# A change to a kernel

A Trainium2 kernel in Tile. Each change is traced through the code before it is run; then its result is given, and at the end why.

## The inputs

From the reference program:

~~~python
D_MODEL = 1024
BATCH = 1
SEQ = 1024
DEPTH = 1
N_MEM = 256
MIX_WIDTH = D_MODEL
POOL_WIDTH = MIX_WIDTH // 2
POOL_GROUPS = 4
POOL_GROUP_DIM = POOL_WIDTH // POOL_GROUPS
POOL_WINDOWS = (2, 4, 8, 16)
GLA_VALUE_WIDTH = MIX_WIDTH - POOL_WIDTH
GLA_KEY_WIDTH = GLA_VALUE_WIDTH // 2
GLA_HEADS = 4
GLA_DK = GLA_KEY_WIDTH // GLA_HEADS
GLA_DV = GLA_VALUE_WIDTH // GLA_HEADS
GLA_GATE_RANK = 16
GLA_GATE_NORMALIZER = 16.0
GLA_CHUNK = 64
OFF_Q = POOL_WIDTH
OFF_K = OFF_Q + GLA_KEY_WIDTH
OFF_V = OFF_K + GLA_KEY_WIDTH
OFF_G = OFF_V + GLA_VALUE_WIDTH
OFF_R = OFF_G + GLA_GATE_RANK
IN_PROJ_WIDTH = OFF_R + GLA_VALUE_WIDTH
XATTN_HEADS = 4
XATTN_HEAD_DIM = D_MODEL // XATTN_HEADS
D_FF = 2816
CONV_WIDTH = 3
EPS = 1e-6
kernel_name = 'hybrid_pool_gla_memxattn_convffn'
_drawn_inputs = setup_inputs
def setup_inputs(seed: int = 0) -> dict:
    key = jax.random.key(seed)
    ks = jax.random.split(key, 24)
    f32 = jnp.float32
    L = DEPTH
    def nrm(k, shape, scale):
        return jax.random.normal(k, shape, f32) * scale
    def gain(k, shape):
        return 1.0 + 0.05 * jax.random.normal(k, shape, f32)
    return {
        'x': jax.random.normal(ks[0], (BATCH, SEQ, D_MODEL), f32),
        'mem': jax.random.normal(ks[1], (BATCH, N_MEM, D_MODEL), f32),
        'norm_mix_w': gain(ks[2], (L, D_MODEL)),
        'w_in': nrm(ks[3], (L, D_MODEL, IN_PROJ_WIDTH), D_MODEL ** -0.5),
        'pool_w': nrm(ks[4], (L, POOL_GROUPS, POOL_GROUP_DIM, POOL_GROUP_DIM), POOL_GROUP_DIM ** -0.5),
        'pool_scale': 0.5 + 0.05 * jax.random.normal(ks[5], (L, POOL_WIDTH), f32),
        'gk_w2': nrm(ks[6], (L, GLA_GATE_RANK, GLA_KEY_WIDTH), GLA_GATE_RANK ** -0.5),
        'gk_b': nrm(ks[7], (L, GLA_KEY_WIDTH), 0.1),
        'gla_norm_w': gain(ks[8], (L, GLA_DV)),
        'w_out': nrm(ks[9], (L, MIX_WIDTH, D_MODEL), MIX_WIDTH ** -0.5),
        'norm_xattn_w': gain(ks[10], (L, D_MODEL)),
        'norm_mem_w': gain(ks[11], (L, D_MODEL)),
        'xattn_wq': nrm(ks[12], (L, D_MODEL, D_MODEL), D_MODEL ** -0.5),
        'xattn_wkv': nrm(ks[13], (L, D_MODEL, 2 * D_MODEL), D_MODEL ** -0.5),
        'xattn_wo': nrm(ks[14], (L, D_MODEL, D_MODEL), D_MODEL ** -0.5),
        'norm_ffn_w': gain(ks[15], (L, D_MODEL)),
        'ffn_w_up': nrm(ks[16], (L, D_MODEL, 2 * D_FF), D_MODEL ** -0.5),
        'ffn_conv_w': nrm(ks[17], (L, CONV_WIDTH, 2 * D_FF), CONV_WIDTH ** -0.5),
        'ffn_conv_b': nrm(ks[18], (L, 2 * D_FF), 0.01),
        'ffn_w_down': nrm(ks[19], (L, D_FF, D_MODEL), D_FF ** -0.5),
        'norm_final_w': gain(ks[20], (D_MODEL,)),
    }
def setup_inputs(seed=0):
    import zlib
    import numpy as np
    out = dict(_drawn_inputs(seed))
    spreads = {}
    factors = {'gk_b': 3.033,
     'norm_xattn_w': 8.0,
     'norm_mem_w': 7.453,
     'ffn_conv_b': 48.639,
     'norm_ffn_w': 8.0}
    for name, (base, spread) in spreads.items():
        noise = np.random.default_rng([zlib.crc32(name.encode()), seed]).standard_normal(out[name].shape)
        drawn = base * np.exp(spread * noise) if base else spread * noise
        out[name] = __import__('jax').numpy.asarray(drawn.astype(out[name].dtype))
    for name, factor in factors.items():
        out[name] = (out[name] * factor).astype(out[name].dtype)
    return out
~~~

## The kernel

This version passes the check below.

~~~python
from contextlib import ExitStack
import concourse.bass as bass
import concourse.tile as tile
from concourse import mybir
from concourse.masks import make_identity
from concourse._compat import with_exitstack
F32 = mybir.dt.float32
F32R = mybir.dt.float32r
AF = mybir.ActivationFunctionType
ALU = mybir.AluOpType
AX = mybir.AxisListType
PSUM = bass.MemoryType.PSUM
P = 128
T = 1024
D = 1024
KT = D // P
TB = 512
NB = T // TB
M = 256
DFF = 2816
NF = DFF // P
EPS = 1e-6
WINDOWS = (2, 4, 8, 16)
HALO = 16
HK = KT // 2
OFF_Q, OFF_K, OFF_V, OFF_R = 512, 768, 1024, 1552
class Pair:
    def __init__(self, hi, lo):
        self.hi, self.lo = hi, lo
    def __getitem__(self, idx):
        return Pair(self.hi[idx], self.lo[idx])
@with_exitstack
def hybrid_layer(ctx: ExitStack, tc: tile.TileContext, x, mem, w_in, pool_w, gk_w2, gk_b, w_out, norm_xattn_w,
                 wq, wkv, wo, norm_ffn_w, w_up, w_down, norm_final_w, xT, memT, vecs, out):
    nc = tc.nc
    const = ctx.enter_context(tc.tile_pool(name="const", bufs=1))
    big = ctx.enter_context(tc.tile_pool(name="big", bufs=40))
    wts = ctx.enter_context(tc.tile_pool(name="wts", bufs=4))
    tmp = ctx.enter_context(tc.tile_pool(name="tmp", bufs=6))
    small = ctx.enter_context(tc.tile_pool(name="small", bufs=8))
    first = ExitStack()
    mixc = first.enter_context(tc.tile_pool(name="mixc", bufs=1))
    psA = ctx.enter_context(tc.tile_pool(name="psA", bufs=5, space=PSUM))
    psB = ctx.enter_context(tc.tile_pool(name="psB", bufs=3, space=PSUM))
    pin = tc.keep_in_program_order
    uid = [0]
    turn = [0]
    def nm(s):
        uid[0] += 1
        return f"{s}{uid[0]}"
    def f4(*shape):
        return big.tile([P, *shape], F32, tag="big", name=nm("f"))
    def r4(*shape):
        return big.tile([P, *shape], F32R, tag="big", name=nm("r"))
    def t2(n=528):
        return tmp.tile([P, n], F32, tag="tmp", name=nm("t"))
    def sc(n):
        return small.tile([P, n], F32, tag="small", name=nm("s"))
    def bankA():
        return psA.tile([P, 512], F32, tag="psA", name=nm("pa"))
    def bankB():
        return psB.tile([P, 512], F32, tag="psB", name=nm("pb"))
    def bankU():
        turn[0] += 1
        return (bankA if turn[0] % 8 in (0, 1, 5, 6, 7) else bankB)()
    def mm3(ps, l, r, start, stop):
        nc.tensor.matmul(ps, l.hi, r.hi, start=start, stop=False)
        nc.tensor.matmul(ps, l.hi, r.lo, start=False, stop=False)
        nc.tensor.matmul(ps, l.lo, r.hi, start=False, stop=stop)
    def split(dst, src, scale=None):
        if scale is None:
            nc.scalar.activation(dst.hi, src, AF.Copy)
            nc.vector.tensor_tensor(dst.lo, src, dst.hi.bitcast(F32), ALU.subtract)
        else:
            nc.scalar.activation(dst.hi, src, AF.Copy, scale=scale)
            nc.vector.scalar_tensor_tensor(dst.lo, src, scale, dst.hi.bitcast(F32), ALU.mult, ALU.subtract)
    def cols(src, c0):
        return chunk((src[:, c0:c0 + P].rearrange("(k p) c -> p k c", p=P), KT, P))
    def rows(src, k0, nk, c0, n, roomy=False):
        return chunk((src[k0 * P:(k0 + nk) * P, c0:c0 + n].rearrange("(k p) c -> p k c", p=P), nk, n), roomy)
    def wunit(src, a, b, roomy=False):
        if roomy:
            t = r4(2, a, b)
            w = Pair(t[:, 0], t[:, 1])
        else:
            w = Pair(wts.tile([P, a, b], F32R, tag="whi", name=nm("wh")),
                     wts.tile([P, a, b], F32R, tag="wlo", name=nm("wl")))
        ia = nc.scalar.activation(w.hi, src, AF.Copy)
        ib = nc.vector.tensor_tensor(w.lo, src, w.hi.bitcast(F32), ALU.subtract)
        if starting:
            pin(ia)
            pin(ib)
        return w
    def chunk(spec, lasting=False):
        src, a, b, roomy = *spec, early[0]
        raw = []
        def issue():
            if not raw:
                raw.append(f4(a, b) if roomy else wts.tile([P, a, b], F32, tag="wraw", bufs=2, name=nm("wr")))
                dma(raw[0], src)
        if roomy:
            issues.append(issue)
        def unit(half):
            issue()
            return wunit(raw[0][:, half * (a // 2):(half + 1) * (a // 2), :], a // 2, b, lasting)
        return [lambda: unit(0), lambda: unit(1)]
    early, issues = [False], []
    class Stream:
        AHEAD = 2
        def __init__(self):
            self.make, self.units, self.pos = [], [], 0
        def load(self, upto):
            while len(self.units) < min(upto, len(self.make)):
                self.units.append(self.make[len(self.units)]())
        def take(self, ahead=AHEAD):
            self.load(self.pos + 1 + ahead)
            w, self.units[self.pos] = self.units[self.pos], None
            self.pos += 1
            return w
    ws = Stream()
    starting, pinned = [True], [True]
    class Job:
        def __init__(self, specs, gen):
            self.specs, self.gen, self.done, self.open, self.limit = specs, gen, False, False, None
    plan = []
    def job(specs, gen):
        j = Job(specs, gen)
        for c in specs:
            ws.make.extend(c)
        plan.append(j)
        return j
    def step():
        if not plan or not plan[0].open:
            return None
        j = plan[0]
        if j.limit is not None:
            if j.limit == 0:
                return None
            j.limit -= 1
        if not hasattr(j.gen, "__next__"):
            j.gen = j.gen()
        for cost in j.gen:
            return cost
        j.done = True
        plan.pop(0)
        return 0.0
    def fill(us):
        while us > 0:
            c = step()
            if c is None:
                return
            us -= c
    def finish(j):
        while not j.done:
            plan[0].open, plan[0].limit = True, None
            step()
    def weave(chain):
        for us in chain:
            fill(us)
    def proj_feat(ps, h, n=TB):
        for k in range(KT):
            if k % 4 == 0:
                w = ws.take()
            mm3(ps, w[:, k % 4, :], h.k(k), k == 0, k == KT - 1)
            yield n * 3 / 2400
    def proj_tok(banks, feat, nk, step_k, n):
        for kc in range(0, nk, step_k // 2):
            w = ws.take()
            for i, ps in enumerate(banks):
                for kk in range(step_k // 2):
                    a = feat.k(kc + kk)
                    mm3(ps, a[:, i * P:(i + 1) * P], w[:, kk, :], kc + kk == 0, kc + kk == nk - 1)
                    yield n * 3 / 2400
    class Feat:
        def __init__(self, n, nk=KT):
            self.per = 1024 // n
            self.hi = [r4(self.per, n) for _ in range(nk // self.per)]
            self.lo = [r4(self.per, n) for _ in range(nk // self.per)]
        def k(self, k):
            return Pair(self.hi[k // self.per][:, k % self.per, :], self.lo[k // self.per][:, k % self.per, :])
        def slot(self, k):
            return Pair(self.hi[k // self.per], self.lo[k // self.per])
        def put(self, k0, nk, c0, n, src, scale=None):
            for j in range(0, nk, self.per):
                m = min(self.per, nk)
                t, o = (k0 + j) // self.per, (k0 + j) % self.per
                split(Pair(self.hi[t][:, o:o + m, c0:c0 + n], self.lo[t][:, o:o + m, c0:c0 + n]),
                      src[:, j:j + m, :], scale)
    class Parts:
        def __init__(self, n, *parts):
            self.n, self.parts = n, list(parts)
        def k(self, k):
            return self.parts[k // self.n].k(k % self.n)
        def slot(self, k):
            return self.parts[k // self.n].slot(k % self.n)
        def put(self, k0, nk, *a):
            self.parts[k0 // self.n].put(k0 % self.n, nk, *a)
    ident = const.tile([P, P], F32, name="ident")
    make_identity(nc, ident)
    halfneg = const.tile([P, 4], F32, name="halfneg")
    nc.gpsimd.memset(halfneg, -0.5)
    def dma(dst, src):
        ins = nc.sync.dma_start(out=dst, in_=src)
        if starting or pinned:
            pin(ins)
    def bcast_row(src, q=nc.gpsimd):
        w = f4(D)
        ins = q.dma_start(out=w, in_=src.partition_broadcast(P))
        if starting:
            pin(ins)
        return w
    def load_x(t):
        xt = f4(D)
        dma(xt, x[t * P:(t + 1) * P, :])
        return xt
    def inv_rms(xt, junk):
        ss, rs = sc(1), sc(1)
        nc.scalar.activation(junk, xt, AF.Square, scale=1.0 / 32, accum_out=ss)
        nc.gpsimd.tensor_scalar(ss, ss, EPS, None, ALU.add)
        nc.gpsimd.tensor_tensor(rs, ss, halfneg[:, 0:1], ALU.pow)
        return rs
    def normed(xt, wb, pool=None):
        y = pool.tile([P, D], F32, tag="y", name=nm("y")) if pool else f4(D)
        nc.vector.scalar_tensor_tensor(y, xt, inv_rms(xt, y), wb, ALU.mult, ALU.mult)
        return y
    def put_T(xn, feat, c0):
        pss = []
        for q in range(2):
            ps = bankB()
            for j in range(4):
                nc.tensor.transpose(ps[:, j * P:(j + 1) * P], xn[:, (4 * q + j) * P:(4 * q + j + 1) * P], ident)
            pss.append(ps.rearrange("p (k c) -> p k c", k=4))
            feat.put(4 * q, 4, c0, P, pss[q])
        return pss
    def norm_feat(tiles, wb, feat, lead=6.0):
        ahead = normed(tiles[0](), wb)
        yield lead
        for i in range(len(tiles)):
            xn = ahead
            if i + 1 < len(tiles):
                ahead = normed(tiles[i + 1](), wb)
            put_T(xn, feat, i * P)
            yield 5.0
    hmix = [None, None]
    vv, gl, kf, qf, rr, mixs = ([None, None] for _ in range(6))
    def vg_job(b):
        def gen():
            v = vv[b] = [f4(2, 512), f4(2, 512)]
            g = gl[b] = t2(64).rearrange("p (t c) -> p t c", t=4)
            for half in range(2):
                banks = [bankA() for _ in range(4)]
                yield from proj_tok([ps[:, 0:264] for ps in banks], hmix[b], KT, 4, 264)
                for i, ps in enumerate(banks):
                    vt = v[i // 2][:, i % 2, :]
                    if half == 0:
                        nc.scalar.activation(vt[:, 0:264], ps[:, 0:264], AF.Copy)
                    else:
                        nc.vector.tensor_copy(g[:, i, :], ps[:, 248:264])
                        nc.scalar.activation(vt[:, 264:512], ps[:, 0:248], AF.Copy)
        return job([rows(w_in, kc, 4, OFF_V + half * 264, 264) for half in range(2) for kc in (0, 4)], gen)
    def feat_job(src, c0, nf, h, evac, n=TB):
        def gen():
            for f in range(nf):
                ps = bankA()
                yield from proj_feat(ps[:, 0:n], h(), n)
                evac(f, ps[:, 0:n])
        return job([cols(src, c0 + f * P) for f in range(nf)], gen)
    def kq_job(b, off, dst):
        def evac(f, ps):
            if f == 0:
                dst[b] = f4(2, TB)
            nc.scalar.activation(dst[b][:, f, :], ps, AF.Copy)
        return feat_job(w_in, off, 2, lambda: hmix[b], evac)
    def r_job(b):
        def evac(f, ps):
            if f == 0:
                rr[b] = [f4(2, TB), f4(2, TB)]
            nc.scalar.activation(rr[b][f // 2][:, f % 2, :], ps, AF.Copy)
        return feat_job(w_in, OFF_R, 4, lambda: hmix[b], evac)
    def pool_mm(b, g, pooled):
        ps = bankB()
        nc.tensor.matmul(ps, poolw[:, g, :], pooled[:, 0:TB], start=True, stop=True)
        split(mixs[b].k(g), ps, pscale(g))
    def pool_job(b):
        def gen():
            pend = None
            for g, w in enumerate(WINDOWS):
                ps = bankA()
                yield from proj_feat(ps, hmix[b])
                pt = t2()
                nc.vector.tensor_copy(pt[:, 0:HALO], phalo[:, g, :])
                nc.scalar.activation(pt[:, HALO:], ps, AF.Copy)
                if b + 1 < NB:
                    nc.vector.tensor_copy(phalo[:, g, :], pt[:, TB:])
                s, o = pt, 0
                for j in range(g + 1):
                    d = 1 << j
                    o += d
                    s2 = t2()
                    nc.vector.tensor_tensor(s2[:, o:], s[:, o:], s[:, o - d:TB + HALO - d], ALU.add)
                    s = s2
                pooled = s2 = t2()
                nc.vector.scalar_tensor_tensor(pooled[:, 0:TB], s[:, HALO:], 1.0 / w, pt[:, HALO:], ALU.mult,
                                               ALU.subtract)
                if b == 0:
                    nc.vector.tensor_tensor(pooled[:, 0:w], s[:, HALO:HALO + w], invcnt[:, 0:w], ALU.mult)
                    nc.vector.tensor_tensor(pooled[:, 0:w], pooled[:, 0:w], pt[:, HALO:HALO + w], ALU.subtract)
                if pend:
                    pool_mm(*pend)
                    yield 0.9
                pend = (b, g, pooled)
            pool_mm(*pend)
        return job([cols(w_in, g * P) for g in range(4)], gen)
    xres = [None] * 8
    tiles = [0]
    def tile_job(src, feat, b, c0):
        def gen():
            us = [ws.take(0) for _ in range(8)]
            tiles[0] = 0
            for i in range(4):
                for h in range(2):
                    ps = bankA()
                    for k in range(KT):
                        mm3(ps[:, 0:256], feat().k(k)[:, i * P:(i + 1) * P], us[4 * h + k // 2][:, k % 2, :],
                            k == 0, k == KT - 1)
                        yield 0.32
                    xr = xres[4 * b + i][:, c0 + h * 256:c0 + (h + 1) * 256]
                    nc.vector.tensor_tensor(xr, ps[:, 0:256], xr, ALU.add)
                tiles[0] = i + 1
        return job([rows(src, kc, 4, c0 + h * 256, 256, h == 1) for h in range(2) for kc in (0, 4)], gen)
    def tok_job(src, feat, b, c0, n, reload=False):
        sk = 1024 // n
        def gen():
            banks = [bankA() for _ in range(4)]
            yield from proj_tok([ps[:, 0:n] for ps in banks], feat(), KT, sk, n)
            if reload:
                for i in range(4):
                    xres[4 * b + i] = load_x(4 * b + i)
            for i in range(4):
                xr = xres[4 * b + i][:, c0:c0 + n]
                nc.vector.tensor_tensor(xr, banks[i][:, 0:n], xr, ALU.add)
        return job([rows(src, kc, sk, c0, n) for kc in range(0, KT, sk)], gen)
    att = {}
    def kmem_evac(f, ps):
        if f == 0:
            att["K"] = Feat(M)
        k = t2(M)
        nc.vector.tensor_tensor(k, ps, att["rs"], ALU.mult)
        att["K"].put(f, 1, 0, M, k.unsqueeze(1))
    def vmem_gen():
        V = att["V"] = [Pair(r4(D), r4(D)) for _ in range(2)]
        for half in range(2):
            banks = [bankA() for _ in range(2)]
            yield from proj_tok(banks, att["m"], KT, 2, 512)
            for i in range(2):
                split(V[i][:, half * 512:(half + 1) * 512], banks[i], att["rsm"][i])
    hx, oo = [None, None], [None, None]
    def q_job(b, hd):
        def evac(f, ps):
            if f == 0:
                att["q", b, hd] = Feat(TB, 2)
            att["q", b, hd].put(f, 1, 0, TB, ps.unsqueeze(1), 0.0625)
        return feat_job(wq, hd * 256, 2, lambda: hx[b], evac)
    J = {}
    early[0] = True
    J["km"] = feat_job(wkv, 0, 8, lambda: att["m"], kmem_evac, M)
    J["vm"] = job([rows(wkv, kc, 2, D + half * 512, 512) for half in range(2) for kc in range(0, KT, 2)], vmem_gen)
    early[0] = False
    for b in range(NB):
        J["vg", b] = vg_job(b)
        J["k", b] = kq_job(b, OFF_K, kf)
        J["q", b] = kq_job(b, OFF_Q, qf)
        J["r", b] = r_job(b)
        J["p", b] = pool_job(b)
        for c0 in (0, 512):
            J["wout", b, c0] = tok_job(w_out, lambda b=b: mixs[b], b, c0, 512, c0 == 0)
    for hd in range(4):
        J["xq", 0, hd] = q_job(0, hd)
    for hd in range(4):
        J["xq", 1, hd] = q_job(1, hd)
        J["wo", 0, hd] = tok_job(wo, lambda: oo[0], 0, hd * 256, 256)
    J["wo", 1, 0] = tok_job(wo, lambda: oo[1], 1, 0, 512)
    J["wo", 1, 512] = tile_job(wo, lambda: oo[1], 1, 512)
    def allow(*keys):
        for k in keys:
            J[k].open = True
    def load_m(i):
        mt = f4(D)
        dma(mt, mem[i * P:(i + 1) * P, :])
        return mt
    vec = const.tile([P, 197], F32, name="vec")
    def wmix(k):
        return vec[:, 181 + k:182 + k]
    def wmem(k):
        return vec[:, 189 + k:190 + k]
    def spread_cols(rs, dst):
        ps = bankB()
        for i, r in enumerate(rs):
            o = t2(P)
            nc.vector.tensor_scalar(o, ident, 0.0, r, ALU.mult, ALU.add)
            nc.tensor.transpose(ps[:, i * P:(i + 1) * P], o, ident)
        nc.scalar.activation(dst, ps[:, 0:P * len(rs)], AF.Copy)
    def by_features(src, c0, n):
        ts = []
        for j in range(0, KT, 1024 // n):
            t = f4(1024 // n, n)
            dma(t, src[j * P:(j + 1024 // n) * P, c0:c0 + n].rearrange("(k p) c -> p k c", p=P))
            ts.append(t)
        return lambda k: ts[k * n // 1024][:, k % (1024 // n), :]
    pin(nc.scalar.dma_start(out=vec, in_=vecs))
    issues[0]()
    mT = by_features(memT, 0, M)
    for k in (1, 2):
        issues[k]()
    att["m"] = Feat(M)
    for h in range(2):
        ws.load(h + 1)
        for k in range(HK * h, HK * h + HK):
            att["m"].put(k, 1, 0, M, mT(k).unsqueeze(1), wmem(k))
    mts = [load_m(0), load_m(1)]
    issues[3]()
    xts = [load_x(0), load_x(1)]
    issues[4]()
    xts += [load_x(2), load_x(3)]
    rsm = att["rsm"] = [inv_rms(t, f4(D)) for t in mts]
    att["rs"] = f4(M)
    def mix_rows(b, tiles):
        rs = [inv_rms(t(), f4(D)) for t in tiles]
        xb = by_features(xT, b * TB, TB)
        yield 6.0
        rsx = f4(TB)
        spread_cols(rs, rsx)
        yield 2.0
        for k in range(KT):
            t = t2(TB)
            nc.vector.scalar_tensor_tensor(t, xb(k), wmix(k), rsx, ALU.mult, ALU.mult)
            split(hmix[b].k(k), t)
            yield 1.5
    hmix[0] = Feat(TB)
    tm = mixc.tile([P, 130], F32, name="tm")
    pin(nc.gpsimd.memset(tm, 0.0))
    pin(nc.gpsimd.memset(tm[0:64, 0:64], -0.0625))
    pin(nc.gpsimd.memset(tm[64:128, 64:128], 0.0625))
    pin(nc.gpsimd.memset(tm[0:64, 128:129], 0.0625))
    pin(nc.gpsimd.memset(tm[64:128, 129:130], 0.0625))
    nc.gpsimd.affine_select(out=tm[0:64, 0:64], in_=tm[0:64, 0:64], pattern=[[-1, 64]], compare_op=ALU.is_gt,
                            fill=0.0, base=0, channel_multiplier=1)
    nc.gpsimd.affine_select(out=tm[64:128, 64:128], in_=tm[64:128, 64:128], pattern=[[1, 64]],
                            compare_op=ALU.is_ge, fill=0.0, base=0, channel_multiplier=-1)
    invcnt = mixc.tile([P, 16], F32, name="invcnt")
    for t in range(16):
        pin(nc.gpsimd.memset(invcnt[:, t:t + 1], 1.0 / (t + 1)))
    glT = mixc.tile([17, TB], F32, name="glT")
    pin(nc.gpsimd.memset(glT, 1.0))
    qbd = mixc.tile([P, 2, 2, P], F32, name="qbd")
    pin(nc.gpsimd.memset(qbd, 0.0))
    state = mixc.tile([P, 2, P], F32, name="state")
    phalo = mixc.tile([P, 4, HALO], F32, name="phalo")
    pin(nc.gpsimd.memset(phalo, 0.0))
    gkw = mixc.tile([17, 256], F32, name="gkw")
    pin(nc.sync.dma_start(out=gkw[0:16, :], in_=gk_w2))
    pin(nc.sync.dma_start(out=gkw[16:17, :], in_=gk_b.rearrange("(o c) -> o c", o=1)))
    poolw = mixc.tile([P, 4, P], F32, name="poolw")
    pin(nc.sync.dma_start(out=poolw, in_=pool_w.rearrange("g c d -> c g d")))
    def cw(j, f):
        return vec[:, j * 44 + f:j * 44 + f + 1]
    def cb(f):
        return vec[:, 132 + f:133 + f]
    def pscale(g):
        return vec[:, 176 + g:177 + g]
    gnw = vec[:, 180:181]
    def gla(b):
        lg = f4(4, 256)
        ps = bankB()
        for i in range(4):
            nc.tensor.transpose(ps[0:16, i * P:(i + 1) * P], gl[b][:, i, :], ident)
        nc.vector.tensor_copy(glT[0:16, :], ps[0:16, :])
        yield 1.5
        zs = []
        for j in range(2):
            ps = bankB()
            for i in range(2):
                c = 2 * j + i
                nc.tensor.matmul(ps[:, i * 256:(i + 1) * 256], glT[:, c * P:(c + 1) * P], gkw, start=True, stop=True)
            a = t2(512)
            nc.scalar.activation(a, ps, AF.Abs)
            zs.append((ps, a))
        for ps, a in zs:
            nc.scalar.activation(a, a, AF.Exp, scale=-1.0)
        for ps, a in zs:
            nc.scalar.activation(a, a, AF.Ln, bias=1.0)
        for j, (ps, a) in enumerate(zs):
            nc.vector.scalar_tensor_tensor(lg[:, 2 * j:2 * j + 2, :].rearrange("p t c -> p (t c)"), ps, 0.0, a,
                                           ALU.min, ALU.subtract)
        yield 8.0
        v, k, q = vv[b], kf[b], qf[b]
        pend = None
        for c in range(4):
            first = b == 0 and c == 0
            cs = slice(c * P, (c + 1) * P)
            vc = v[c // 2][:, c % 2, :]
            ps = bankB()
            gm = ps[:, 0:260].rearrange("p (h i) -> p h i", h=2)
            for hp in range(2):
                nc.tensor.matmul(gm[:, hp, :], lg[:, c, hp * P:(hp + 1) * P], tm, start=True, stop=True)
            e1 = t2(260).rearrange("p (h i) -> p h i", h=2)
            nc.scalar.activation(e1, gm, AF.Exp)
            kk = t2(512)
            ks = kk[:, 0:256].rearrange("p (h i) -> p h i", h=2)
            kt = kk[:, 256:512]
            nc.scalar.activation(ks, gm[:, :, 0:P], AF.Exp, scale=-1.0)
            qs = qbd
            for hh in range(2):
                ps_ = slice(64 * hh, 64 * hh + 64)
                nc.vector.scalar_tensor_tensor(qs[ps_, :, hh, :], q[ps_, :, cs], 0.125, e1[ps_, :, 0:P],
                                               ALU.mult, ALU.mult)
            nc.vector.tensor_tensor(ks, ks, k[:, :, cs], ALU.mult)
            if not first:
                for hp in range(2):
                    nc.vector.tensor_scalar(state[:, hp, :], state[:, hp, :], e1[:, hp, P:P + 1], None, ALU.mult)
            if pend:
                pend()
            yield 3.5
            ps = bankB()
            for hp in range(2):
                nc.tensor.matmul(ps[:, hp * 256:(hp + 1) * 256], ks[:, hp, :],
                                 qs[:, hp, :, :].rearrange("p h i -> p (h i)"), start=True, stop=True)
            st = t2(512)
            nc.scalar.activation(st, ps, AF.Copy)
            st3 = st.rearrange("p (h i) -> p h i", h=4)
            nc.gpsimd.affine_select(out=st3, in_=st3, pattern=[[0, 4], [1, P]], compare_op=ALU.is_ge, fill=0.0,
                                    base=0, channel_multiplier=-1)
            ps = bankB()
            for hp in range(2):
                nc.tensor.transpose(ps[:, hp * P:(hp + 1) * P], ks[:, hp, :], ident)
            nc.scalar.activation(kt, ps[:, 0:256], AF.Copy)
            yield 3.0
            po = bankB()
            for h in range(4):
                hp, hh = h // 2, h % 2
                o = po[:, h * P:(h + 1) * P]
                nc.tensor.matmul(o, st3[:, h, :], vc[:, h * P:(h + 1) * P], start=True, stop=first)
                if not first:
                    nc.tensor.matmul(o, qs[:, hp, hh, :], state[:, hp, :], start=False, stop=True)
            if not (b == NB - 1 and c == 3):
                ps = bankB()
                kv = ps.rearrange("p (h e) -> p h e", h=2)
                for hp in range(2):
                    nc.tensor.matmul(kv[:, hp, :], kt[:, hp * P:(hp + 1) * P], vc[:, hp * 256:(hp + 1) * 256],
                                     start=True, stop=True)
                for hh in range(2):
                    ps_ = slice(64 * hh, 64 * hh + 64)
                    kvd = kv[ps_, :, hh * P:(hh + 1) * P]
                    if first:
                        nc.vector.tensor_copy(state[ps_, :, :], kvd)
                    else:
                        nc.vector.tensor_tensor(state[ps_, :, :], kvd, state[ps_, :, :], ALU.add)
                for hp in range(2):
                    nc.vector.tensor_scalar(state[:, hp, :], state[:, hp, :], e1[:, hp, P + 1:P + 2], None, ALU.mult)
            on = t2(512)
            on3 = on.rearrange("p (h e) -> p h e", h=4)
            po3 = po.rearrange("p (h e) -> p h e", h=4)
            nc.scalar.activation(on, po, AF.Square)
            ss = sc(4)
            nc.vector.tensor_reduce(ss, on3, AX.X, ALU.add)
            nc.gpsimd.tensor_scalar(ss, ss, 1.0 / P, EPS, ALU.mult, ALU.add)
            rs = sc(4)
            nc.gpsimd.tensor_tensor(rs, ss, halfneg, ALU.pow)
            nc.vector.tensor_tensor(on3, po3, rs.unsqueeze(2).broadcast_to([P, 4, P]), ALU.mult)
            def close(on3=on3, c=c, cs=cs):
                finish(J["r", b])
                if c == 0:
                    for t in rr[b]:
                        nc.scalar.activation(t, t, AF.Silu)
                ps = bankB()
                for h in range(4):
                    nc.tensor.transpose(ps[:, h * P:(h + 1) * P], on3[:, h, :], ident)
                ps3 = ps.rearrange("p (h e) -> p h e", h=4)
                m = t2(512).rearrange("p (h e) -> p h e", h=4)
                for j in range(2):
                    nc.vector.scalar_tensor_tensor(m[:, 2 * j:2 * j + 2, :], ps3[:, 2 * j:2 * j + 2, :], gnw,
                                                   rr[b][j][:, :, cs], ALU.mult, ALU.mult)
                mixs[b].put(4, 4, c * P, P, m)
            pend = close
            yield 3.5
        yield 2.0
        pend()
    starting.clear()
    allow("km", "vm")
    fill(2.5)
    spread_cols(rsm, att["rs"])
    weave(mix_rows(0, [lambda i=i: xts[i] for i in range(4)]))
    finish(J["vm"])
    pinned.clear()
    mixs[0] = Feat(TB)
    finish(J["q", 0])
    allow(("r", 0), ("p", 0))
    J["wout", 0, 0].open, J["wout", 0, 0].limit = True, 16
    weave(gla(0))
    finish(J["p", 0])
    J["wout", 0, 0].limit = None
    allow(("wout", 0, 0), ("wout", 0, 512))
    hmix[1] = Feat(TB)
    weave(mix_rows(1, [lambda i=i: load_x(4 + i) for i in range(4)]))
    finish(J["q", 1])
    mixs[1] = Feat(TB)
    allow(("r", 1), ("p", 1))
    wb_x = bcast_row(norm_xattn_w)
    J["wout", 1, 0].open, J["wout", 1, 0].limit = True, 16
    weave(gla(1))
    finish(J["p", 1])
    J["wout", 1, 0].limit = None
    allow(("wout", 1, 0), ("wout", 1, 512))
    hx[0] = Feat(TB)
    weave(norm_feat([lambda i=i: xres[i] for i in range(4)], wb_x, hx[0]))
    def attend(b, hd):
        q, K, V = att["q", b, hd], att["K"], att["V"]
        if hd == 0:
            oo[b] = Parts(2)
        pT = Feat(TB, 2)
        prs = []
        for i in range(2):
            ps = bankB()
            for t in range(2):
                ts_ = slice((2 * i + t) * P, (2 * i + t + 1) * P)
                for kk in range(2):
                    mm3(ps[:, t * M:(t + 1) * M], q.k(kk)[:, ts_], K.k(2 * hd + kk), kk == 0, kk == 1)
            ps3 = ps.rearrange("p (t m) -> p t m", t=2)
            mx = sc(2)
            nc.vector.tensor_reduce(mx, ps3, AX.X, ALU.max, negate=True)
            pr = t2(512)
            sm = sc(2)
            for t in range(2):
                nc.scalar.activation(pr[:, t * M:(t + 1) * M], ps3[:, t, :], AF.Exp,
                                     bias=mx[:, t:t + 1], accum_out=sm[:, t:t + 1])
            rc = sc(2)
            nc.vector.reciprocal(rc, sm)
            for t in range(2):
                nc.vector.tensor_scalar(pr[:, t * M:(t + 1) * M], pr[:, t * M:(t + 1) * M],
                                        rc[:, t:t + 1], None, ALU.mult)
            prs.append(pr)
            yield 2.5 + i
        for i in range(2):
            ps = bankB()
            for mc in range(2):
                for t in range(2):
                    nc.tensor.transpose(ps[:, (2 * mc + t) * P:(2 * mc + t + 1) * P],
                                        prs[i][:, t * M + mc * P:t * M + (mc + 1) * P], ident)
            pT.put(0, 2, 2 * i * P, 2 * P, ps.rearrange("p (j t) -> p j t", j=2))
            yield 1.5 + i
        o = Feat(TB, 2)
        oo[b].parts.append(o)
        for e in range(2):
            f = 2 * hd + e
            ps = bankA()
            for mc in range(2):
                mm3(ps, V[mc][:, f * P:(f + 1) * P], pT.k(mc), mc == 0, mc == 1)
            o.put(e, 1, 0, TB, ps.unsqueeze(1))
    finish(J["wout", 1, 512])
    allow(("xq", 0, 0))
    hx[1] = Feat(TB)
    weave(norm_feat([lambda i=i: xres[4 + i] for i in range(4)], wb_x, hx[1]))
    finish(J["xq", 0, 0])
    for hd in range(4):
        nxt = ("xq", 0, hd + 1) if hd < 3 else ("xq", 1, 0)
        allow(nxt)
        weave(attend(0, hd))
        finish(J[nxt])
    for hd in range(4):
        finish(J["xq", 1, hd])
        allow(("wo", 0, hd))
        weave(attend(1, hd))
    finish(J["wo", 0, 3])
    allow(("wo", 1, 0), ("wo", 1, 512))
    wb_f = bcast_row(norm_ffn_w)
    first.close()
    ypool = ExitStack()
    ybuf = ypool.enter_context(tc.tile_pool(name="ybuf", bufs=2))
    dram = ctx.enter_context(tc.tile_pool(name="dram", bufs=1, space=bass.MemoryType.DRAM))
    XS = [dram.tile([P, D], F32, name=f"xd{t}", tag=f"xd{t}") for t in range(8)]
    def spill(t):
        nc.gpsimd.dma_start(out=XS[t], in_=xres[t])
    def less(dst, a, b):
        nc.vector.tensor_tensor(dst, a, b, ALU.subtract)
    def add(dst, a, b):
        nc.vector.tensor_tensor(dst, a, b, ALU.add)
    def copy(dst, src):
        nc.scalar.activation(dst, src, AF.Copy)
    def quad(t):
        return t.rearrange("p (k c) -> p k c", k=HK)
    class Blocks:
        def __init__(self):
            self.first = Feat(TB)
            self.raw, self.done = {}, {}
        def rows_T(self, xn):
            out = []
            for q in range(2):
                p = bankB()
                for j in range(4):
                    nc.tensor.transpose(p[:, j * P:(j + 1) * P], xn[:, (4 * q + j) * P:(4 * q + j + 1) * P], ident)
                out.append(p)
            return out
        def half0(self, i, xn):
            r = f4(2, 512)
            self.raw["T3", i], self.raw["T4", i] = r[:, 0], r[:, 1]
            for q, p in enumerate(self.rows_T(xn)):
                self.first.put(4 * q, 4, i * P, P, quad(p))
                copy(r[:, q], p)
        def half1(self, i, xn):
            if "T2" not in self.done:
                self.done["T2"] = Feat(TB, HK)
            b12, b22 = self.rows_T(xn)
            r = f4(2, 512)
            self.raw["T1", i], self.raw["B22", i] = r[:, 0], r[:, 1]
            t3, t4, t = self.raw["T3", i], self.raw["T4", i], t2(512)
            less(r[:, 0], b12, t3)
            less(t, b22, r[:, 0])
            self.done["T2"].put(0, HK, i * P, P, quad(t))
            copy(r[:, 1], b22)
            less(t3, t, t3)
            less(t4, t4, t)
        def split(self, *names):
            for n in names:
                self.done[n] = Feat(TB, HK)
                for i in range(4):
                    self.done[n].put(0, HK, i * P, P, quad(self.raw.pop((n, i))))
        def __getitem__(self, n):
            if n in ("B11", "B21"):
                return lambda k: self.first.k(k + HK * (n == "B21"))
            return self.done[n].k
    HB = Blocks()
    def norm0(blocks, wb):
        ahead = normed(xres[0], wb)
        yield 6.0
        for i in range(4):
            xn = ahead
            if i < 3:
                ahead = normed(xres[i + 1], wb)
            blocks.half0(i, xn)
            yield 5.0
    weave(norm0(HB, wb_f))
    for t in range(4):
        spill(t)
    finish(J["wo", 1, 0])
    plan[0].open = True
    for i in range(4):
        while tiles[0] <= i:
            step()
        if i:
            HB.half1(i - 1, xn)
        xn = normed(xres[4 + i], wb_f, ybuf)
        spill(4 + i)
        if i == 2:
            ws.load(ws.pos + 4)
    finish(J["wo", 1, 512])
    ypool.close()
    upp = ExitStack()
    wsum = upp.enter_context(tc.tile_pool(name="wsum", bufs=2))
    def s2():
        return wsum.tile([P, 512], F32, tag="wsum", name=nm("ws"))
    NPRE = 3
    KH = NF // 2
    raws = [1]
    G = [dram.tile([P, 2, TB], F32, name=f"gd{f}", tag=f"gd{f}") for f in range(NF)]
    def padd(dst, a, b):
        nc.gpsimd.tensor_tensor(dst, a, b, ALU.add)
    def mm3c(ps, l, r, start, stop):
        kw = dict(skip_group_check=True)
        nc.tensor.matmul(ps, l.hi, r.hi, start=start, stop=False, **kw)
        nc.tensor.matmul(ps, l.hi, r.lo, start=False, stop=False, **kw)
        nc.tensor.matmul(ps, l.lo, r.hi, start=False, stop=stop, **kw)
    def product(ps, B, fresh):
        w = ws.take()
        for k in range(HK):
            mm3c(ps, w[:, k, :], B(k), fresh and k == 0, k == HK - 1)
            yield 0.7
    def raw_up(f, i):
        raws[0] += 1
        pool, tag, bufs = (wsum, "wraw3", 1) if raws[0] % 3 == 0 else (wts, "wraw", 2)
        t = pool.tile([P, KT, P], F32, tag=tag, bufs=bufs, name=nm("wr"))
        c0 = (i * NF + f) * P
        dma(t, w_up[:, c0:c0 + P].rearrange("(k p) c -> p k c", p=P))
        return t[:, 0:HK, :], t[:, HK:KT, :]
    def up_units(f, part):
        st = {}
        q = nc.vector if f < 2 else nc.gpsimd
        def v4():
            return s2().rearrange("p (k c) -> p k c", k=HK)
        def u1():
            st[11], st[12] = raw_up(f, 0)
            return wunit(st[11], HK, P)
        def u6():
            if 11 not in st:
                st[11], st[12] = raw_up(f, 0)
            st[21], st[22] = raw_up(f, 1)
            st[1], st[2] = v4(), v4()
            q.tensor_tensor(st[1], st[21], st[22], ALU.add)
            q.tensor_tensor(st[2], st[1], st[11], ALU.subtract)
            return wunit(st[2], HK, P)
        def u7():
            st[3] = v4()
            q.tensor_tensor(st[3], st[11], st[21], ALU.subtract)
            return wunit(st[3], HK, P)
        def u3():
            q.tensor_tensor(st[2], st[12], st[2], ALU.subtract)
            return wunit(st[2], HK, P)
        head = [u1, lambda: wunit(st[12], HK, P)]
        tail = [u6, lambda: wunit(st[1], HK, P), u7, u3, lambda: wunit(st[22], HK, P)]
        return {"pre": head, "post": tail, "all": head + tail}[part]
    begun = {}
    def up_pre(f):
        def gen():
            x, z = bankA(), bankA() if f < 2 else bankB()
            yield from product(x, HB["B11"], True)
            yield from product(z, HB["B21"], True)
            begun[f] = x, z
        return job([up_units(f, "pre")], gen)
    def conv(u, f):
        c = f4(2, TB)
        u, v = (t.rearrange("p b t -> p (b t)") for t in (u, c))
        nc.scalar.activation(v, u, AF.Identity, bias=cb(f), scale=cw(2, f))
        nc.vector.scalar_tensor_tensor(v[:, 1:], u[:, 0:T - 1], cw(1, f), v[:, 1:], ALU.mult, ALU.add)
        nc.vector.scalar_tensor_tensor(v[:, 2:], u[:, 0:T - 2], cw(0, f), v[:, 2:], ALU.mult, ALU.add)
        return c
    def up(f):
        pre = f < NPRE
        def gen():
            if pre:
                x, z = begun.pop(f)
            else:
                x = bankU()
                yield from product(x, HB["B11"], True)
            sa, ug = f4(2, TB), f4(2, TB)
            copy(sa[:, 0, :], x)
            if not pre:
                z = bankU()
                yield from product(z, HB["B21"], True)
            add(ug[:, 0, :], z, sa[:, 0, :])
            yield from product(x, HB["T2"], False)
            copy(sa[:, 1, :], x)
            if f == NF - 1:
                down_ahead(4)
            y = bankB() if f in (0, 2) else bankA() if f == 1 else bankU()
            yield from product(y, HB["T1"], True)
            sb, uv = f4(2, TB), f4(2, TB)
            copy(sb[:, 1, :], y)
            yield from product(x, HB["T3"], False)
            copy(sb[:, 0, :], x)
            padd(uv[:, 1, :], sb[:, 0, :], sb[:, 1, :])
            yield from product(y, HB["B22"], False)
            add(ug[:, 1, :], y, sa[:, 1, :])
            cg = conv(ug, f)
            yield from product(x, HB["T4"], False)
            copy(uv[:, 0, :], x)
            cv = conv(uv, NF + f)
            nc.scalar.activation(cg, cg, AF.Silu)
            nc.vector.tensor_tensor(cg, cg, cv, ALU.mult)
            dma(G[f], cg)
        return job([up_units(f, "post" if pre else "all")], gen)
    R = [None] * 8
    a1, a2 = [None] * KH, [None] * KH
    wd = w_down.rearrange("(h k p) c -> k p h c", h=2, p=P)
    count = [0]
    spare = []
    def raw_down(src, r):
        count[0] += 1
        if spare and count[0] % 2:
            t = spare[0].tile([P, 2, 512], F32, tag="draw", name=nm("wr"))
        else:
            t = wts.tile([P, 2, 512], F32, tag="wraw", bufs=2, name=nm("wr"))
        dma(t, src.rearrange("p (a c) -> p a c", a=2) if r else src)
        return t[:, 0, :], t[:, 1, :]
    nunit = [0]
    def unit(src):
        if nunit[0] % 12 < 4:
            w = Pair(wts.tile([P, 512], F32R, tag="whi", name=nm("wh")),
                     wts.tile([P, 512], F32R, tag="wlo", name=nm("wl")))
        else:
            t = r4(2, 512)
            w = Pair(t[:, 0, :], t[:, 1, :])
        nunit[0] += 1
        split(w, src)
        return w
    def units15(k):
        g1, g2 = a1[k], a2[k] = f4(2, TB), f4(2, TB)
        dma(g1, G[k])
        b11, b12 = raw_down(wd[k, :, 0, :], True)
        dma(g2, G[KH + k])
        yield unit(g1[:, 0, :]), unit(b11)
        less(b12, b12, b11)
        s1 = t2(512)
        add(s1, g1[:, 1, :], g2[:, 1, :])
        less(g1[:, 1, :], g1[:, 0, :], g1[:, 1, :])
        yield unit(s1), unit(b12)
        less(g1[:, 0, :], g2[:, 1, :], g1[:, 1, :])
    def units63(k):
        g1, g2 = a1[k], a2[k]
        b11, b12 = raw_down(wd[k, :, 0, :], True)
        b22, s4 = t2(512), t2(512)
        dma(b22, wd[k, :, 1, 512:1024])
        less(b12, b22, b12)
        add(b12, b12, b11)
        less(s4, g2[:, 0, :], g1[:, 0, :])
        six = unit(g1[:, 0, :]), unit(b12)
        nc.scalar.activation(g1[:, 0, :], b12, AF.Copy)
        yield six
        yield unit(s4), unit(b22)
    def units72(k):
        g1, g2 = a1[k], a2[k]
        b11, b21 = raw_down(wd[k, :, :, 0:512], False)
        less(b11, g1[:, 0, :], b11)
        less(g1[:, 0, :], b21, g1[:, 0, :])
        yield unit(g1[:, 1, :]), unit(b11)
        yield unit(g2[:, 0, :]), unit(b21)
    def units4(k):
        yield unit(a2[k][:, 1, :]), unit(a1[k][:, 0, :])
    feed = (u for us in (units15, units63, units72, units4) for k in range(KH) for u in us(k))
    ready = []
    def down_ahead(n):
        while len(ready) < n:
            ready.append(next(feed, None))
    def take():
        down_ahead(5)
        return ready.pop(0)
    LAST = 4
    def down():
        def banks():
            return [bankU() for _ in range(4)]
        def run(ps, fresh, stop):
            a, b = take()
            for t in range(4):
                mm3c(ps[t], a[:, t * P:(t + 1) * P], b, fresh, stop)
                yield 0.7
        def both(U, V, fu, fv, beside=None):
            for k in range(KH):
                yield from run(U, fu and k == 0, k == KH - 1)
                yield from run(V, fv and k == 0, k == KH - 1)
                if beside and k < 8:
                    beside(k)
        lo, hi = slice(0, 512), slice(512, D)
        def onto(t0, hs, ps):
            for t in range(4):
                add(R[t0 + t][:, hs], ps[t], R[t0 + t][:, hs])
        def residual(t):
            hs, r = (lo, hi)[t // 4], t2(512)
            dma(r, XS[t][:, hs])
            add(R[t][:, hs], R[t][:, hs], r)
        X, Y = banks(), banks()
        yield from both(X, Y, True, True)
        for t in range(8):
            R[t] = f4(D)
        for t in range(4):
            copy(R[t][:, lo], X[t])
        for t in range(4):
            copy(R[4 + t][:, hi], Y[t])
        for t in range(8):
            hs = (hi, lo)[t // 4]
            dma(R[t][:, hs], XS[t][:, hs])
        yield from both(X, Y, False, False)
        onto(0, hi, X)
        onto(0, hi, Y)
        turn[0] += 4
        Z = banks()
        wb = bcast_row(norm_final_w)
        yield from both(X, Z, False, True, residual)
        onto(4, hi, X)
        onto(0, lo, Z)
        sq = [sc(2) for _ in range(4)]
        for k in range(KH - LAST):
            yield from run(X, False, False)
            if k < 4:
                nc.sync.dma_start(out=out[k * P:(k + 1) * P, :], in_=normed(R[k], wb))
                y, r = t2(512), R[4 + k][:, hi]
                nc.scalar.activation(y, r, AF.Square, scale=1.0 / 32, accum_out=sq[k][:, 1:2])
                nc.vector.tensor_scalar(sq[k][:, 1:2], sq[k][:, 1:2], EPS, None, ALU.add)
                nc.vector.tensor_tensor(r, r, wb[:, hi], ALU.mult)
        last = [take() for _ in range(LAST)]
        for t in range(4):
            for i, (a, b) in enumerate(last):
                mm3c(X[t], a[:, t * P:(t + 1) * P], b, False, i == LAST - 1)
                yield 0.7
            s, rs = t2(512), sc(1)
            r, rh = R[4 + t][:, lo], R[4 + t][:, hi]
            add(r, X[t], r)
            nc.scalar.activation(s, r, AF.Square, scale=1.0 / 32, accum_out=sq[t][:, 0:1])
            nc.vector.tensor_tensor(r, r, wb[:, lo], ALU.mult)
            nc.gpsimd.tensor_tensor(rs, sq[t][:, 0:1], sq[t][:, 1:2], ALU.add)
            nc.gpsimd.tensor_tensor(rs, rs, halfneg[:, 0:1], ALU.pow)
            nc.vector.tensor_scalar(r, r, rs, None, ALU.mult)
            nc.scalar.activation(rh, rh, AF.Copy, scale=rs)
            for q, h, hs in ((nc.sync, r, lo), (nc.scalar, rh, hi)):
                q.dma_start(out=out[(4 + t) * P:(5 + t) * P, hs], in_=h)
    for f in range(NPRE):
        up_pre(f)
    for f in range(NF):
        up(f)
    plan[0].open = True
    fill(5.0)
    ws.load(ws.pos + 3)
    HB.half1(3, xn)
    while len(plan) > NF:
        finish(plan[0])
    HB.split("T1", "T3", "B22", "T4")
    for j in list(plan):
        finish(j)
    upp.close()
    spare.append(ctx.enter_context(tc.tile_pool(name="draw", bufs=2)))
    job([], down)
    finish(plan[0])
_INS = ["x", "mem", "w_in", "pool_w", "gk_w2", "gk_b", "w_out", "norm_xattn_w", "xattn_wq", "xattn_wkv", "xattn_wo",
        "norm_ffn_w", "ffn_w_up", "ffn_w_down", "norm_final_w", "xT", "memT", "vecs"]
def kernel(**inputs):
    import numpy as _np
    import concourse.bacc as _bacc
    from concourse.bass_utils import run_bass_kernel_spmd as _run
    nc = _bacc.Bacc("TRN2", target_bir_lowering=False, num_devices=1)
    given = {k: _np.asarray(v) if k == "norm_final_w" else _np.asarray(v)[0] for k, v in inputs.items()}
    given["xT"], given["memT"] = given["x"].T, given["mem"].T
    given["vecs"] = _np.concatenate([given[k].reshape(-1, P).T for k in (
        "ffn_conv_w", "ffn_conv_b", "pool_scale", "gla_norm_w", "norm_mix_w", "norm_mem_w")], axis=1)
    arrays, args = {}, []
    for name in _INS:
        a = _np.ascontiguousarray(given[name])
        arrays[f"in_{name}_dram"] = a
        args.append(nc.dram_tensor(f"in_{name}_dram", a.shape, mybir.dt.from_np(a.dtype), kind="ExternalInput").ap())
    args.append(nc.dram_tensor("out_0_dram", (T, D), F32, kind="ExternalOutput").ap())
    with tile.TileContext(nc) as tc:
        hybrid_layer(tc, *args)
    r = _run(nc, [arrays], core_ids=[0])
    return r.results[0]["out_0_dram"].reshape(1, T, D)
~~~

## The check

Each version is built for the chip and then run in the instruction-level simulator with its race detector on. The run must end, and the outputs must be finite and agree with the reference within bounds. A version can fail by a data race, a semaphore race, a deadlock, NaN or inf, wrong values, a read of memory that it has not written, or a refusal by the build. The simulator fills memory that was never written with NaN and refuses most reads of bytes that still belong to an earlier tile. Tile gives a tile its slot at its first write; tiles of one tag take their slots in the order in which the code first writes them, while other ready work may be reordered; a deadlock over slots is found when the kernel is built.

## Change 1, to the kernel above

~~~diff
--- before.py
+++ after.py
@@ -30,7 +30,7 @@
     def __getitem__(self, idx):
         return Pair(self.hi[idx], self.lo[idx])
 @with_exitstack
-def hybrid_layer(ctx: ExitStack, tc: tile.TileContext, x, mem, w_in, pool_w, gk_w2, gk_b, w_out, norm_xattn_w,
+def hybrid_layer(ctx: ExitStack, tc: tile.TileContext, x, mem, norm_mix_w, w_in, pool_w, gk_w2, gk_b, w_out, norm_xattn_w,
                  wq, wkv, wo, norm_ffn_w, w_up, w_down, norm_final_w, xT, memT, vecs, out):
     nc = tc.nc
     const = ctx.enter_context(tc.tile_pool(name="const", bufs=1))
@@ -332,10 +332,10 @@
         sk = 1024 // n
         def gen():
             banks = [bankA() for _ in range(4)]
-            yield from proj_tok([ps[:, 0:n] for ps in banks], feat(), KT, sk, n)
             if reload:
                 for i in range(4):
                     xres[4 * b + i] = load_x(4 * b + i)
+            yield from proj_tok([ps[:, 0:n] for ps in banks], feat(), KT, sk, n)
             for i in range(4):
                 xr = xres[4 * b + i][:, c0:c0 + n]
                 nc.vector.tensor_tensor(xr, banks[i][:, 0:n], xr, ALU.add)
@@ -363,8 +363,8 @@
         return feat_job(wq, hd * 256, 2, lambda: hx[b], evac)
     J = {}
     early[0] = True
+    J["vm"] = job([rows(wkv, kc, 2, D + half * 512, 512) for half in range(2) for kc in range(0, KT, 2)], vmem_gen)
     J["km"] = feat_job(wkv, 0, 8, lambda: att["m"], kmem_evac, M)
-    J["vm"] = job([rows(wkv, kc, 2, D + half * 512, 512) for half in range(2) for kc in range(0, KT, 2)], vmem_gen)
     early[0] = False
     for b in range(NB):
         J["vg", b] = vg_job(b)
@@ -410,18 +410,24 @@
     pin(nc.scalar.dma_start(out=vec, in_=vecs))
     issues[0]()
     mT = by_features(memT, 0, M)
-    for k in (1, 2):
-        issues[k]()
+    issues[1]()
+    issues[2]()
+    mts = [load_m(0)]
+    issues[3]()
+    mts.append(load_m(1))
+    issues[4]()
+    xts = [load_x(0)]
+    issues[5]()
+    wb_mix = bcast_row(norm_mix_w, nc.sync)
+    for i in (6, 7, 8):
+        xts.append(load_x(i - 5))
+        issues[i]()
     att["m"] = Feat(M)
-    for h in range(2):
-        ws.load(h + 1)
-        for k in range(HK * h, HK * h + HK):
-            att["m"].put(k, 1, 0, M, mT(k).unsqueeze(1), wmem(k))
-    mts = [load_m(0), load_m(1)]
-    issues[3]()
-    xts = [load_x(0), load_x(1)]
-    issues[4]()
-    xts += [load_x(2), load_x(3)]
+    ws.load(1)
+    for k in range(KT):
+        att["m"].put(k, 1, 0, M, mT(k).unsqueeze(1), wmem(k))
+        if k in (1, 4):
+            ws.load(2 + k // 4)
     rsm = att["rsm"] = [inv_rms(t, f4(D)) for t in mts]
     att["rs"] = f4(M)
     def mix_rows(b, tiles):
@@ -586,11 +592,13 @@
         yield 2.0
         pend()
     starting.clear()
-    allow("km", "vm")
-    fill(2.5)
+    allow("vm", "km")
+    fill(12.0)
+    weave(norm_feat([lambda i=i: xts[i] for i in range(4)], wb_mix, hmix[0], 3.0))
+    finish(J["vm"])
+    fill(2.0)
     spread_cols(rsm, att["rs"])
-    weave(mix_rows(0, [lambda i=i: xts[i] for i in range(4)]))
-    finish(J["vm"])
+    finish(J["km"])
     pinned.clear()
     mixs[0] = Feat(TB)
     finish(J["q", 0])
@@ -760,7 +768,7 @@
         return wsum.tile([P, 512], F32, tag="wsum", name=nm("ws"))
     NPRE = 3
     KH = NF // 2
-    raws = [1]
+    raws = [0]
     G = [dram.tile([P, 2, TB], F32, name=f"gd{f}", tag=f"gd{f}") for f in range(NF)]
     def padd(dst, a, b):
         nc.gpsimd.tensor_tensor(dst, a, b, ALU.add)
@@ -1007,7 +1015,7 @@
     spare.append(ctx.enter_context(tc.tile_pool(name="draw", bufs=2)))
     job([], down)
     finish(plan[0])
-_INS = ["x", "mem", "w_in", "pool_w", "gk_w2", "gk_b", "w_out", "norm_xattn_w", "xattn_wq", "xattn_wkv", "xattn_wo",
+_INS = ["x", "mem", "norm_mix_w", "w_in", "pool_w", "gk_w2", "gk_b", "w_out", "norm_xattn_w", "xattn_wq", "xattn_wkv", "xattn_wo",
         "norm_ffn_w", "ffn_w_up", "ffn_w_down", "norm_final_w", "xT", "memT", "vecs"]
 def kernel(**inputs):
     import numpy as _np
~~~

### Trace

1. Hunks in order.
   - Signature and `_INS` gain `norm_mix_w`, in the same position (after `mem`).
   - `tok_job`: the four `load_x` tiles (tag `big`) are first written before `proj_tok` instead of after it.
   - Job order: `J["vm"]` is made before `J["km"]`, so `issues[0..7]` are value chunks, `issues[8..15]` are key chunks, and `plan` starts vm, km.
   - Prologue: nine chunks are issued, interleaved with `mts`, `xts` and a new `wb_mix`. `ws.load` is called with 1, 2, 3.
   - Main start: `fill(12.0)`, then `norm_feat` with lead 3.0, `finish(vm)`, `fill(2.0)`, `spread_cols(rsm, att["rs"])`, `finish(km)`.
   - `raws = [0]`: the phase of the `wraw3`/`wraw` choice changes.

2. Argument binding. `args` follows `_INS`, then `out`. The order is x, mem, norm_mix_w, w_in, the same as the signature. `given` takes `[0]` of every input except `norm_final_w`, so `norm_mix_w` is (1024,). `partition_broadcast(P)` then fills a [128,1024] tile from `nc.sync`. It is a plain fp32 DMA with a repeated source, which the Trainium skill's DMA page allows. Binding closes.

3. `big` slots in the prologue (40 slots of 4 KiB). First writes in order: vm0 (1), memT (2), vm1, vm2, mts0, vm3, mts1, vm4, xts0, vm5, wb_mix, xts1, vm6, xts2, vm7, xts3, km0. That is 18 tiles. `Feat(M)` has per=4, so 2 hi and 2 lo: 22. The two `inv_rms` junk tiles bring it to 24, with memT and vm0 already past their last reads. V adds 4, `hmix[0]` adds 8, and `y` holds at most two live at once. Even with no earlier release that gives 38, and vm1 to vm5 are dead by the time `hmix` is written. `Feat(M)` for K adds 4 after more value chunks have died. No slot cycle arises here.

4. Weight units. `rows(...)` without `roomy` gives `lasting=False`, so units use `whi`/`wlo` with 4 bufs. With its default `ahead`, `take` loads pos+3, so in the value and key jobs at most three units are live. The chunk order matches the stream order because `ws.make` is extended in the same `job` calls. This closes.

5. `tok_job`. Do four earlier `big` tiles overflow? When `wout 0` starts in `gla(0)`, the live tiles are at most V 4, K 4, hmix 8, v 2, k 1, q 1, rr 2, lg 1, mixs 8 and xres 4, which is 35. In `gla(1)`, wout comes after `p` in `plan`, so `hmix[1]` is past its last reader. Live are V 4, K 4, xres 8, v 2, k 1, q 1, rr 2, lg 1, mixs 8, wb_x 1: 32. During `mix_rows(1)`: V 4, K 4, mixs 8, xres 4, hmix 8, xb 4, rsx 1 and two transients, which is 35. The loads also stay ahead of the adds that read `xr`. This closes.

6. `raws`. The pre units have their own `st`, and the post part reloads under `if 11 not in st`. Pre raws are counts 1, 2, 3, with 3 in `wraw3`. Post f=0 is 4, 5 (both `wraw`), f=1 is 6 (`wraw3`), 7, and f=2 is 8, 9. At most two raws of one f are live, the last reader `wunit(st[22])` comes before the next f's first load, and `wraw` holds two. Even a pair falling wholly in `wraw` fits. This closes.

7. Who writes `att["rs"]`, and who reads it? The tile comes from `att["rs"] = f4(M)`, with no write. The only writer is `spread_cols(rsm, att["rs"])`, ending in `nc.scalar.activation(dst, ...)`. The reader is `kmem_evac`: `nc.vector.tensor_tensor(k, ps, att["rs"], ALU.mult)`. Does any km evacuation get traced before `spread_cols`?
   - In the kernel before the change: km is first and `fill(2.5)` runs steps of 256*3/2400 = 0.32. Seven steps give 2.24, the eighth gives 2.56 and stops. `evac(0)` comes only when the ninth step resumes the generator, and by then `spread_cols` has been traced.
   - After the change: vm is first. `proj_tok(banks, att["m"], KT, 2, 512)` yields 0.64 per mm3, 8 units times 2 banks per half, so 32 yields in all, or 20.48.

8. The fills by hand. `fill(12.0)`: after 18 steps 11.52 is used, and the 19th makes 12.16. Its 17th step wrote V half 0 after the first 16 yields. 13 vm yields remain.
   `weave(norm_feat(..., 3.0))` fills 3.0, then 5.0 four times.
   - `fill(3.0)`: 4 steps use 2.56, and the fifth makes 3.20. 8 remain.
   - First `fill(5.0)`: 7 steps use 4.48, and the eighth makes 5.12. 0 remain, but the generator has not ended.
   - Second `fill(5.0)`: the first step evacuates V half 1, sets `done`, pops vm and returns 0.0.

9. Is km shut at that point? `allow("vm", "km")` set `J["km"].open = True`, its `limit` is None, and it is now `plan[0]`. So the same `fill(5.0)` goes on with km. Steps one to eight use 2.56 and make the eight mm3 of f=0. The ninth resumes `proj_feat` past its end, and `evac(f, ps[:, 0:n])` runs with f=0: it builds `Feat(M)`, takes `t2(M)` and traces the multiply by `att["rs"]`. The fill continues to 16 steps. The two later 5.0 fills evacuate more features.

10. Could anything have written `att["rs"]` earlier? `spread_cols` for it stands after the weave, after `finish(J["vm"])` and after `fill(2.0)`. The `norm_feat` path never calls it. `mix_rows(0)` is gone, and its `spread_cols` call wrote into `rsx`, not `att["rs"]`. Dependencies are tracked in traced order, so the later write is ordered after the early read as an overwrite, not before it. The suspicion in step 7 stands: the read has no producer, and the tile has no first write and hence no slot at that point.

11. Remaining places. `att["rsm"]` is made before any vm evacuation, so V is scaled from written values. `hmix[0]` is filled by the end of the weave, and vg 0, which is not opened before then, reads it later. `fill(2.0)` after the weave only advances km further, so it changes nothing for step 9.

12. Weighing. The fault depends on Python trace order, not on the schedule, so it is certain: the first key feature blocks are multiplied by a reciprocal-rms tile that no earlier instruction wrote. The expected result is a rejected read of unwritten memory. NaN in K and from there in the attention is the next possible appearance of the same fault. A build stop over a tile without a slot is less likely. No other hunk shows a failure.

Verdict before the run: it reads memory that it has not written, or goes out of bounds (chance of passing: 4 in 100).

### Result

The version read memory that it had not written, or went out of bounds.

~~~text
RuntimeError: Attempt to read data for sbuf tensor f35_168 (id: 43) accessed memory that's potentially conflicting with
  - f11_108 (line 52, id: 19)
~~~

## Trying a fix

Steps 7 and 9 found this fault. Counting `nm` calls, `f35` is `att["rs"]` and `f11` the value chunk raw from `issues[5]`. The repair must write `att["rs"]` before any key evacuation; moving `spread_cols` ahead of the weave does so and keeps the new job order.

~~~diff
--- before.py
+++ after.py
@@ -595,8 +595,8 @@
     allow("vm", "km")
     fill(12.0)
+    spread_cols(rsm, att["rs"])
     weave(norm_feat([lambda i=i: xts[i] for i in range(4)], wb_mix, hmix[0], 3.0))
     finish(J["vm"])
     fill(2.0)
-    spread_cols(rsm, att["rs"])
     finish(J["km"])
     pinned.clear()
~~~

`fill(12.0)` traces 19 of the 32 value steps, so no key step precedes the moved write, and both `rsm` tiles already exist. `att["rs"]` now takes its `big` slot before `hmix[0]`; about 30 of 40 slots are live then. `spread_cols` adds one `psB` bank and two short `tmp` tiles beside the two `psA` banks of the value job. The remaining risk is a later fault that the simulator stop hid, for example in the moved `load_x` or the new `raws` phase. Chance of passing: 90 in 100.

The patched version passed the check.

The pass confirms that the scale has to be written before the first key evacuation. The patch cures the fault and keeps the new job order and `allow("vm", "km")`, so key steps may still fill the weave. In return `att["rs"]` holds its slot from before `hmix[0]`. Opening km only after the weave would be another place to mend. The try's figure of about 30 live slots is too high: about 29 `big` tiles had been written by then, but the code has finished with several of them, such as both `memT` tiles and the first value chunks. The earlier `load_x` and `raws = [0]` were not tested alone, and the patched version was not run on a chip.

## Why change 1 failed

A read is served only by a write traced before it: Tile's dependencies follow the code's trace order, and the stated check refuses bytes of an earlier tile. Before the change `fill(2.5)` protected these lines, since it stopped after eight key steps, one short of the evacuation. A chip would be harmed too: 55 key steps are traced before `spread_cols`, so nothing computes the scale before the first six key feature blocks are multiplied by it.

The trace in hindsight. Steps 7 to 9 decided it, and their counts hold on recount: 32 value yields, spent as 19, 5 and 8, then the ninth key step. The result settles which appearance comes first: a rejected read, not NaN and not a build stop. It also shows that the tile had been given bytes that conflict with an earlier tile, so the end of step 10 is wrong: the tile does have a first write, the later `spread_cols`, and the read was of bytes given to it. In the patched version `att["rs"]` adds one to step 3's count, so the bound of 38 becomes 39, which still fits in 40. The clearances of slots, weight units and `raws` in steps 3 to 6 are consistent with the pass of the patched version, which keeps those lines.

To carry over. When jobs drained by cost budgets are reordered, count the steps of every fill up to each evacuation, past the end of the first job into the next open one, and check that each side tile it reads has already been written in trace order.
